# Earlier start of each block's first projection steps: evacuating two down-projection banks in every block, moved weight splits, a two-part gate sigmoid and a new order in the post-mix norm loop

A Trainium2 kernel in raw Bass, reviewed for correctness before it was run.

## The reference

~~~python
import math
import jax, jax.numpy as jnp
from jax import lax
import numpy as np
D_MODEL = 1024
BATCH = 1
SEQ = 2048
DEPTH = 1
DEC_BATCH = 1
DEC_SEQ = 32
PAST_LEN = 4096
CHUNK = 64
WINDOW = 128
WINDOW_CHUNKS = WINDOW // CHUNK
HEAD_DIM = 64
N_HEADS = D_MODEL // HEAD_DIM
N_KV_HEADS = max(1, N_HEADS // 8)
GROUP = N_HEADS // N_KV_HEADS
ATTN_WIDTH = N_HEADS * HEAD_DIM
KV_WIDTH = N_KV_HEADS * HEAD_DIM
CONV_CHANNELS = D_MODEL
CONV_WIDTH = 31
N_BRANCHES = 2
D_FF = ((8 * D_MODEL + 3 * 256 - 1) // (3 * 256)) * 256
N_BUCKETS = 32
MAX_DISTANCE = 128
EPS = 1e-6
NEG_INF = -1e30
IN_WIDTH = ATTN_WIDTH + 2 * KV_WIDTH + 2 * CONV_CHANNELS + N_BRANCHES * D_MODEL
kernel_name = "hybrid_swa_sink_conformer_conv_stream_step"
def rmsnorm(x, g):
    xf = x.astype(jnp.float32)
    y = xf * lax.rsqrt(jnp.mean(xf * xf, axis=-1, keepdims=True) + EPS)
    return (y * g.astype(jnp.float32)).astype(x.dtype)
def layernorm(x, g, b):
    xf = x.astype(jnp.float32)
    mu = jnp.mean(xf, axis=-1, keepdims=True)
    xc = xf - mu
    y = xc * lax.rsqrt(jnp.mean(xc * xc, axis=-1, keepdims=True) + EPS)
    return (y * g.astype(jnp.float32) + b.astype(jnp.float32)).astype(x.dtype)
def t5_bucket(rel):
    half = N_BUCKETS // 2
    max_exact = half // 2
    ret = jnp.where(rel > 0, half, 0)
    n = jnp.abs(rel)
    nf = jnp.maximum(n, 1).astype(jnp.float32)
    large = max_exact + (jnp.log(nf / max_exact) / math.log(MAX_DISTANCE / max_exact)
                         * (half - max_exact)).astype(jnp.int32)
    large = jnp.minimum(large, half - 1)
    return ret + jnp.where(n < max_exact, n, large)
def rel_bias(table, rel):
    b = table[t5_bucket(rel)].astype(jnp.float32)
    return jnp.transpose(b, (2, 0, 1)).reshape(N_KV_HEADS, GROUP, rel.shape[0], rel.shape[1])
def sink_attention(q, k, v, bias, valid, sink):
    scale = HEAD_DIM ** -0.5
    s = jnp.einsum('bcqkgd,bcjkd->bckgqj', q.astype(jnp.float32), k.astype(jnp.float32)) * scale + bias
    s = jnp.where(valid[None, :, None, None, None, :], s, NEG_INF)
    sk = sink.astype(jnp.float32).reshape(1, 1, N_KV_HEADS, GROUP, 1, 1)
    m = jnp.maximum(jnp.max(s, axis=-1, keepdims=True), sk)
    p = jnp.exp(s - m)
    denom = jnp.sum(p, axis=-1, keepdims=True) + jnp.exp(sk - m)
    o = jnp.einsum('bckgqj,bcjkd->bcqkgd', p / denom, v.astype(jnp.float32))
    return o.astype(q.dtype)
def split_projection(h, w_in):
    B, T = h.shape[0], h.shape[1]
    z = h @ w_in
    idx = [ATTN_WIDTH, ATTN_WIDTH + KV_WIDTH, ATTN_WIDTH + 2 * KV_WIDTH,
           ATTN_WIDTH + 2 * KV_WIDTH + CONV_CHANNELS, ATTN_WIDTH + 2 * KV_WIDTH + 2 * CONV_CHANNELS]
    q, k, v, u_a, u_b, gl = jnp.split(z, idx, axis=-1)
    q = q.reshape(B, T, N_KV_HEADS, GROUP, HEAD_DIM)
    k = k.reshape(B, T, N_KV_HEADS, HEAD_DIM)
    v = v.reshape(B, T, N_KV_HEADS, HEAD_DIM)
    u = u_a * jax.nn.sigmoid(u_b)
    g = jax.nn.sigmoid(gl).reshape(B, T, N_BRANCHES, D_MODEL)
    return q, k, v, u, g
def prompt_attention(q, k, v, table, sink):
    B, T = q.shape[0], q.shape[1]
    n_c = T // CHUNK
    pad = WINDOW_CHUNKS * CHUNK
    qb = q.reshape(B, n_c, CHUNK, N_KV_HEADS, GROUP, HEAD_DIM)
    def band(t):
        tp = jnp.pad(t, ((0, 0), (pad, 0), (0, 0), (0, 0)))
        tp = tp.reshape(B, n_c + WINDOW_CHUNKS, CHUNK, N_KV_HEADS, HEAD_DIM)
        return jnp.concatenate([tp[:, i:i + n_c] for i in range(WINDOW_CHUNKS + 1)], axis=2)
    J = (WINDOW_CHUNKS + 1) * CHUNK
    rel = jnp.arange(J)[None, :] - pad - jnp.arange(CHUNK)[:, None]
    key_pos = jnp.arange(n_c)[:, None] * CHUNK - pad + jnp.arange(J)[None, :]
    valid = key_pos >= 0
    o = sink_attention(qb, band(k), band(v), rel_bias(table, rel), valid, sink)
    return o.reshape(B, T, ATTN_WIDTH)
def sample_attention(q, k_all, v_all, table, sink):
    B, S = q.shape[0], q.shape[1]
    J = k_all.shape[1]
    rel = jnp.arange(J)[None, :] - WINDOW - jnp.arange(S)[:, None]
    valid = jnp.ones((1, J), dtype=bool)
    o = sink_attention(q[:, None], k_all[:, None], v_all[:, None], rel_bias(table, rel), valid, sink)
    return o.reshape(B, S, ATTN_WIDTH)
def conv_branch(u_hist, w_dw, b_dw, ln_g, ln_b, w_pw):
    rhs = w_dw.reshape(CONV_WIDTH, 1, CONV_CHANNELS).astype(u_hist.dtype)
    y = lax.conv_general_dilated(u_hist, rhs, window_strides=(1,), padding='VALID',
                                 dimension_numbers=('NWC', 'WIO', 'NWC'),
                                 feature_group_count=CONV_CHANNELS) + b_dw
    y = jax.nn.silu(layernorm(y, ln_g, ln_b))
    return y @ w_pw
def merge_and_ffn(x, attn, conv, g, w_out, g_post_mix, g_pre_ffn, w_ffn_gate, w_ffn_up, w_ffn_down, g_post_ffn):
    m = g[:, :, 0] * attn + g[:, :, 1] * conv
    x = x + rmsnorm(m @ w_out, g_post_mix)
    h = rmsnorm(x, g_pre_ffn)
    f = (jax.nn.silu(h @ w_ffn_gate) * (h @ w_ffn_up)) @ w_ffn_down
    return x + rmsnorm(f, g_post_ffn)
def setup_inputs(seed: int = 0) -> dict:
    key = jax.random.key(seed)
    ks = jax.random.split(key, 22)
    nrm = jax.random.normal
    f32 = jnp.float32
    return {
        "x_prompt": nrm(ks[0], (BATCH, SEQ, D_MODEL), f32),
        "x_sample": nrm(ks[1], (DEC_BATCH, DEC_SEQ, D_MODEL), f32),
        "cache_k": nrm(ks[2], (DEPTH, DEC_BATCH, WINDOW, N_KV_HEADS, HEAD_DIM), f32),
        "cache_v": nrm(ks[3], (DEPTH, DEC_BATCH, WINDOW, N_KV_HEADS, HEAD_DIM), f32),
        "state_conv": 0.5 * nrm(ks[4], (DEPTH, DEC_BATCH, CONV_WIDTH - 1, CONV_CHANNELS), f32),
        "rel_bias_table": 0.5 * nrm(ks[5], (N_BUCKETS, N_HEADS), f32),
        "attn_sink": 0.5 * nrm(ks[6], (DEPTH, N_HEADS), f32),
        "g_pre_mix": 1.0 + 0.1 * nrm(ks[7], (DEPTH, D_MODEL), f32),
        "w_in": nrm(ks[8], (DEPTH, D_MODEL, IN_WIDTH), f32) * D_MODEL ** -0.5,
        "w_dw": nrm(ks[9], (DEPTH, CONV_WIDTH, CONV_CHANNELS), f32) * CONV_WIDTH ** -0.5,
        "b_dw": 0.02 * nrm(ks[10], (DEPTH, CONV_CHANNELS), f32),
        "ln_g": 1.0 + 0.1 * nrm(ks[11], (DEPTH, CONV_CHANNELS), f32),
        "ln_b": 0.02 * nrm(ks[12], (DEPTH, CONV_CHANNELS), f32),
        "w_conv_out": nrm(ks[13], (DEPTH, CONV_CHANNELS, D_MODEL), f32) * CONV_CHANNELS ** -0.5,
        "w_out": nrm(ks[14], (DEPTH, D_MODEL, D_MODEL), f32) * D_MODEL ** -0.5,
        "g_post_mix": 1.0 + 0.1 * nrm(ks[15], (DEPTH, D_MODEL), f32),
        "g_pre_ffn": 1.0 + 0.1 * nrm(ks[16], (DEPTH, D_MODEL), f32),
        "w_ffn_gate": nrm(ks[17], (DEPTH, D_MODEL, D_FF), f32) * D_MODEL ** -0.5,
        "w_ffn_up": nrm(ks[18], (DEPTH, D_MODEL, D_FF), f32) * D_MODEL ** -0.5,
        "w_ffn_down": nrm(ks[19], (DEPTH, D_FF, D_MODEL), f32) * D_FF ** -0.5,
        "g_post_ffn": 1.0 + 0.1 * nrm(ks[20], (DEPTH, D_MODEL), f32),
    }
def reference(x_prompt, x_sample, cache_k, cache_v, state_conv, rel_bias_table, attn_sink,
              g_pre_mix, w_in, w_dw, b_dw, ln_g, ln_b, w_conv_out, w_out, g_post_mix,
              g_pre_ffn, w_ffn_gate, w_ffn_up, w_ffn_down, g_post_ffn):
    yp = x_prompt
    ys = x_sample
    kp_l, vp_l, cp_l, ks_l, vs_l, cs_l = [], [], [], [], [], []
    for l in range(DEPTH):
        h = rmsnorm(yp, g_pre_mix[l])
        q, k, v, u, g = split_projection(h, w_in[l])
        attn = prompt_attention(q, k, v, rel_bias_table, attn_sink[l])
        u_hist = jnp.pad(u, ((0, 0), (CONV_WIDTH - 1, 0), (0, 0)))
        conv = conv_branch(u_hist, w_dw[l], b_dw[l], ln_g[l], ln_b[l], w_conv_out[l])
        kp_l.append(k[:, -WINDOW:])
        vp_l.append(v[:, -WINDOW:])
        cp_l.append(u[:, -(CONV_WIDTH - 1):])
        yp = merge_and_ffn(yp, attn, conv, g, w_out[l], g_post_mix[l], g_pre_ffn[l],
                           w_ffn_gate[l], w_ffn_up[l], w_ffn_down[l], g_post_ffn[l])
        h = rmsnorm(ys, g_pre_mix[l])
        q, k, v, u, g = split_projection(h, w_in[l])
        k_all = jnp.concatenate([cache_k[l], k], axis=1)
        v_all = jnp.concatenate([cache_v[l], v], axis=1)
        attn = sample_attention(q, k_all, v_all, rel_bias_table, attn_sink[l])
        u_hist = jnp.concatenate([state_conv[l], u], axis=1)
        conv = conv_branch(u_hist, w_dw[l], b_dw[l], ln_g[l], ln_b[l], w_conv_out[l])
        ks_l.append(k_all[:, -WINDOW:])
        vs_l.append(v_all[:, -WINDOW:])
        cs_l.append(u_hist[:, -(CONV_WIDTH - 1):])
        ys = merge_and_ffn(ys, attn, conv, g, w_out[l], g_post_mix[l], g_pre_ffn[l],
                           w_ffn_gate[l], w_ffn_up[l], w_ffn_down[l], g_post_ffn[l])
    return (yp, ys, jnp.stack(kp_l), jnp.stack(vp_l), jnp.stack(cp_l),
            jnp.stack(ks_l), jnp.stack(vs_l), jnp.stack(cs_l))
_drawn_inputs = setup_inputs
def setup_inputs(seed=0):
    import zlib
    import numpy as np
    out = dict(_drawn_inputs(seed))
    spreads = {}
    factors = {'attn_sink': 8.0, 'ln_b': 3.53}
    for name, (base, spread) in spreads.items():
        noise = np.random.default_rng([zlib.crc32(name.encode()), seed]).standard_normal(out[name].shape)
        drawn = base * np.exp(spread * noise) if base else spread * noise
        out[name] = __import__('jax').numpy.asarray(drawn.astype(out[name].dtype))
    for name, factor in factors.items():
        out[name] = (out[name] * factor).astype(out[name].dtype)
    return out
~~~

## The kernel before

This version passed the check below.

Parts that the change does not touch are left out, as marked.

~~~python
from contextlib import ExitStack
import numpy as np
import concourse.bass as bass
from concourse import mybir
F32 = mybir.dt.float32
F32R = mybir.dt.float32r
ACT = mybir.ActivationFunctionType
ALU = mybir.AluOpType
P = 128
D = 1024
KT = D // P
HD = 64
NH = 16
FF = 2816
FT = FF // P
SEQ = 2048
S = 32
WIN = 128
TAPS = 31
HIST = TAPS - 1
T = 512
NB = SEQ // T
TX = T + S
UW = HIST + T + HIST + S
YW = UW - HIST
YS = T + HIST
WIN0 = TX - P
SR = P - S
NEG = -1e30
EPS = 1e-6
ND = 3 * P
KINDS = (["glu_b", "glu_a"] * KT + ["q"] * KT + ["k", "v"] + ["gate"] * 2 * KT + ["conv"] * KT
         + ["out"] * KT + ["ffn_gate", "ffn_up"] * FT + ["down"] * FT)
NS = len(KINDS)
S_Q = 2 * KT
S_K = S_Q + KT
S_A = S_K + 2
S_C = S_A + 2 * KT
S_W = S_C + KT
S_F = S_W + KT
S_D = S_F + 2 * FT
HALF_W = KT // 2
HALF_D = FT // 2
BY_ACT = ("glu_b", "q", "gate", "ffn_gate")
BY_DVE = ("glu_a", "k", "v", "conv", "ffn_up")
RAW = 3
UNITS = 4 * (T // P)
def build(nc, x_prompt, x_sample, w_stream, w_dw, gains, sink, table, onehot, ident, g_post,
# ... lines 49 to 51 left out
    with ctx:
# ... lines 53 to 130 left out
        PS = ctx.enter_context(nc.psum_tensor("PS", [P, 8, T], F32))
        toep_dram = nc.dram_tensor("toep_dram", [P, NH * ND], F32, kind="Internal").ap()
        def sem(name):
            return ctx.enter_context(nc.semaphore(name))
# ... lines 135 to 144 left out
        sq0_ok = sem("sq0_ok")
        pss_ok, prs_ok, pn_ok, stash_ok = sem("pss_ok"), sem("prs_ok"), sem("pn_ok"), sem("stash_ok")
        x1_in, gp_in, y_out = sem("x1_in"), sem("gp_in"), sem("y_out")
        qs_hi_ok, qs_lo_ok, qk_done, mx_ok, ttr_done = (sem("qs_hi_ok"), sem("qs_lo_ok"),
# ... lines 149 to 155 left out
        yn_ok, ahi_ok, afull_ok, alo_ok = sem("yn_ok"), sem("ahi_ok"), sem("afull_ok"), sem("alo_ok")
        sig_ok, ga_ok, m_ok, mhi_ok, mlo_ok = (sem("sig_ok"), sem("ga_ok"), sem("m_ok"),
                                               sem("mhi_ok"), sem("mlo_ok"))
        fhi_ok, flo_ok = sem("fhi_ok"), sem("flo_ok")
# ... lines 160 to 183 left out
        def norm_tile(b, tt, second):
# ... lines 185 to 187 left out
            return n + tt
        def post_tile(b, tt, second):
            return 8 * b + tiles(b) * second + tt
        U0 = [UNITS * b for b in range(NB)]
# ... lines 192 to 195 left out
        def zbank(b, s):
            if not ext(b):
                return s % 2
            return 0 if S_A <= s < S_C else 2 * (s % 2)
        def z(b, s):
            k = zbank(b, s)
            return PS[:, k:k + 2, 0:TX // 2] if ext(b) else PS[:, k:k + 1, 0:T]
        def over(b, t):
            return t.rearrange("p (a n) -> p a n", a=2 if ext(b) else 1)
        def tok0(b, tt):
            return WIN0 if tt == 4 else P * tt
        def rows(tt):
            return slice(SR, P) if tt == 4 else slice(0, P)
        def obank(b, half, tt):
            return (half * tiles(b) + tt) % 8
        def stashed(b, half, tt):
            return ext(b) and half == 0 and tt < 2
        def o_half(b, half, tt, second):
            if stashed(b, half, tt):
                return (ostash_d if second else ostash_w)[rows(tt), tt, :]
            return PS[rows(tt), obank(b, half, tt), :]
        def pair(b, tt, second):
            if not second:
                k = 4 + 2 * (tt % 2)
                return k, k + 1
            if ext(b):
                k = 2 * (tt % 4)
                return k, k + 1
            return tt, tt + 4
        def split_step(b, s):
            g = G(b, s) + 1
            if s == S_F:
                return None
            return g if g < NB * NS else None
        def s0_at(s, b):
            if ext(b):
                return None, None, None
            n, k = tiles(b + 1), s - S_D
            start = k // 2 if k % 2 == 0 and k // 2 < n else None
            trans = (k - 1) // 2 if k % 2 == 1 and (k - 1) // 2 < n else None
            out = (k - 2) // 2 if k >= 2 and k % 2 == 0 and (k - 2) // 2 < n else None
            return start, trans, out
        def post_order(b):
            n = tiles(b)
            if ext(b):
                first, lags, count = [(tt, None, None, None) for tt in range(n)], (2 * n, 0, 1, 2), n + 2
            else:
                first, lags, count = [], (0, 2, 3, 4), n + 4
            return first + [tuple(i - lag if 0 <= i - lag < n else None for lag in lags)
                            for i in range(count)]
        def up_out(eng, b, kp):
            eng.wait_ge(z_dve, by_dve(b, S_F + 2 * (2 * kp + 1) + 1))
        def s0_loads(b, tt):
            n = norm_tile(b, tt, 0)
# ... lines 250 to 253 left out
        NCONV = KT * TAPS
        assert sum(conv_ops(s) for s in range(NS)) >= NCONV
        @block.sync
        def _(sp):
# ... lines 258 to 276 left out
            def store_y(b):
                m = post_tile(b, tiles(b) - 1, 1)
                sp.wait_ge(pn_ok, m + 1)
                sp.dma_start(y_prompt[b * T:(b + 1) * T, :].rearrange("(t p) d -> p t d", p=P),
                             x1[:, 0:4, :]).then_inc(y_out, 16)
                if ext(b):
                    sp.dma_start(y_sample, x1[SR:P, 4, :]).then_inc(y_out, 16)
            load_x(0, 0)
            for dst, src in ((ident_sb, ident), (gn, gains), (dw, w_dw), (sink_sb, sink),
# ... lines 286 to 301 left out
            for b in range(NB):
                for s in range(NS):
# ... lines 304 to 324 left out
                    if s == S_W:
                        sp.wait_ge(w_used, G(b, S_W))
                        sp.dma_start(x1[:, 0:4, :], x_prompt[b * T:(b + 1) * T, :]
                                     .rearrange("(t p) d -> p t d", p=P)).then_inc(x1_in, 16)
                        if ext(b):
                            sp.dma_start(x1[SR:P, 4, :], x_sample).then_inc(x1_in, 16)
                            sp.wait_ge(u_saved, NB + 1)
                            sp.dma_start(conv_p, u_hist[:]).then_inc(win_out, 16)
                            sp.dma_start(conv_s, u_new[:]).then_inc(win_out, 16)
                    if not ext(b) and s >= S_D - 1:
                        k = s + 1 - S_D
                        if k % 2 == 0 and k // 2 < tiles(b + 1):
                            load_x(b + 1, k // 2)
# ... lines 338 to 341 left out
        def _(pool):
            links = [0]
            def link(ins):
                links[0] += 1
                ins.then_inc(pool_chain, 1)
                pool.wait_ge(pool_chain, links[0])
            def split_lo(g):
                if g is None:
                    return
                pool.wait_ge(w_hi_ok, g + 1)
                if g >= 2:
                    pool.wait_ge(w_used, g - 1)
                nc.gpsimd.tensor_tensor(w_lo[:, g % 2, :], w_raw[:, g % RAW, :],
                                        w_hi[:, g % 2, :].bitcast(F32), ALU.subtract).then_inc(w_lo_ok, 1)
            def inv_rms(b, tt, second):
                n = norm_tile(b, tt, second)
                c = n % 4
                pool.wait_ge(ss_ok, n + 1)
                if n >= 4:
                    pool.wait_ge(hs_ok, n - 3)
                link(nc.gpsimd.tensor_scalar(rstd[:, c:c + 1], ssq[:, c:c + 1], 1.0 / D, EPS,
                                             ALU.mult, ALU.add))
                nc.gpsimd.tensor_tensor(rstd[:, c:c + 1], rstd[:, c:c + 1], neghalf[:, c:c + 1],
                                        ALU.pow).then_inc(rs_ok, 1)
            def post_inv_rms(b, tt, second):
                m = post_tile(b, tt, second)
                c = tt
                pool.wait_ge(pss_ok, m + 1)
                if m > tt:
                    pool.wait_ge(pn_ok, m - tt)
                link(nc.gpsimd.tensor_tensor(prs[:, c, :], pss[:, tt, 0:1], pss[:, tt, 1:2], ALU.add))
                link(nc.gpsimd.tensor_scalar(prs[:, c, :], prs[:, c, :], 1.0 / D, EPS,
# ... lines 374 to 383 left out
            nc.gpsimd.memset(pss[:], 1.0).then_inc(setup_ok, 1)
            pool.wait_ge(setup_ok, 8)
            for tt in range(4):
                inv_rms(0, tt, 0)
            split_lo(0)
            for b in range(NB):
                for s in range(NS):
                    split_lo(split_step(b, s))
                    if S_A <= s < S_C:
                        i = s - S_A
                        for n in [i] if i < 15 else range(i, units(b)):
                            pool.wait_ge(rl_ok, U0[b] + n + 1)
                            nc.gpsimd.tensor_tensor(p[:], p[:], rl.unsqueeze(2).broadcast_to([P, 4, 2 * P]),
                                                    ALU.mult).then_inc(p_ok, 1)
                    if s == S_C:
                        pool.wait_ge(sig_ok, b + 1)
                        pool.wait_ge(o_out, (U0[b] + units(b)) // 2)
                        for t in range(KT):
                            nc.gpsimd.tensor_tensor(gates[:, t, 0:cols(b)], gates[:, t, 0:cols(b)],
                                                    q[:, t, 0:cols(b)], ALU.mult).then_inc(ga_ok, 1)
                    if s == S_F - 1:
                        for tt in range(tiles(b)):
                            post_inv_rms(b, tt, 0)
                        for tt in range(tiles(b)):
                            inv_rms(b, tt, 1)
                            if tt == 2:
                                split_lo(G(b, S_F + 1))
                    if s >= S_D:
                        start, _, _ = s0_at(s, b)
                        if start is not None:
                            inv_rms(b + 1, start, 0)
                for tt in range(tiles(b)):
                    post_inv_rms(b, tt, 1)
        @block.tensor
        def _(pe):
            def weights(g):
                pe.wait_ge(w_lo_ok, g + 1)
            def transpose_tile(b, tt, second):
                n = norm_tile(b, tt, second)
                pe.wait_ge(hs_ok, n + 1)
                if not second and tt >= 2:
                    pe.wait_ge(hf_ok, n - 1)
                if second and ext(b):
                    pe.wait_ge(pn_ok, post_tile(b, 4, 0) + 1)
                    if tt == 4:
                        pe.wait_ge(hf_ok, n - 3)
# ... lines 430 to 450 left out
            def first_ffn_steps(b, parts):
                for s in (S_F, S_F + 1):
                    weights(G(b, s))
                for (c0, n, off), tt in parts:
                    pe.wait_ge(hlo_ok, norm_tile(b, tt, 1) + 1)
                    for s in (S_F, S_F + 1):
                        g, k0 = G(b, s), zbank(b, s)
                        out = PS[:, k0 + off[0], off[1]:off[1] + n]
# ... lines 459 to 465 left out
                            last.then_inc(w_used, 1)
            def token_major(b, s, s0, x_hi, x_lo, kts, n_half):
                g, half, i = G(b, s), (s - s0) // n_half, (s - s0) % n_half
                weights(g)
                for kk in range(2):
                    for tt in range(tiles(b)):
                        t0 = tok0(b, tt)
                        out = PS[:, obank(b, half, tt), :]
                        hi, lo = x_hi[:, kts[kk], t0:t0 + P], x_lo[:, kts[kk], t0:t0 + P]
                        wk = [w[:, g % 2, kk * T:(kk + 1) * T] for w in (w_hi, w_lo)]
                        first, last_k = i == 0 and kk == 0, i == n_half - 1 and kk == 1
                        if ext(b) and half == 1 and first and tt >= 3:
                            pe.wait_ge(stash_ok, 2 * (s0 == S_D) + tt - 2)
                        nc.tensor.matmul(out, hi, wk[0], start=first, stop=False)
                        nc.tensor.matmul(out, hi, wk[1], start=False, stop=False)
                        last = nc.tensor.matmul(out, lo, wk[0], start=False, stop=last_k)
                last.then_inc(w_used, 1)
            def values_of(b, s):
                g, k0 = G(b, s), zbank(b, s)
                weights(g)
                result_out(pe, b, s - 2)
                for tt in range(tiles(b)):
                    t0, out = tok0(b, tt), PS[:, k0 + tt // 4, (tt % 4) * P:(tt % 4 + 1) * P]
                    for k in range(KT):
                        hi, lo = h_hi[:, k, t0:t0 + P], h_lo[:, k, t0:t0 + P]
# ... lines 491 to 557 left out
            pe.wait_ge(const_in, 16 * 8)
            nc.tensor.matmul(PS[0:NH, 0, 0:ND], table_sb[:], onehot_sb[:], start=True,
                             stop=True).then_inc(toep_mm, 1)
            pe.wait_ge(setup_ok, 8)
            for tt in range(4):
                transpose_tile(0, tt, 0)
            pe.wait_ge(toep_sb, 1)
            for b in range(NB):
                ypieces = [(0, T, 0)] + ([(YS, S, 1)] if ext(b) else [])
                for s in range(NS):
                    if s == 0:
                        pe.wait_ge(hlo_ok, norm_tile(b, tiles(b) - 1, 0) + 1)
                    if s < 2 and b:
                        pe.wait_ge(pn_ok, post_tile(b - 1, 2 * s + 1 if ext(b) else s, 1) + 1)
                    if s < S_A - 1:
                        feature_major(b, s, h_hi, h_lo, groups(b))
                    elif s == S_A - 1:
                        values_of(b, s)
                    elif s < S_C:
                        i = s - S_A
                        if i == 0:
                            result_out(pe, b, S_A - 1)
                            result_out(pe, b, S_A - 2)
                            if b:
                                pe.wait_ge(pn_ok, post_tile(b - 1, tiles(b - 1) - 1, 1) + 1)
                        scores(b, i)
                        if i:
# ... lines 585 to 595 left out
                    elif s < S_W:
# ... lines 597 to 600 left out
                        feature_major(b, s, act_hi, act_lo, ypieces)
                    elif s < S_F:
                        i = (s - S_W) % HALF_W
                        pe.wait_ge(mlo_ok, b * KT + 2 * i + 2)
# ... lines 605 to 608 left out
                        token_major(b, s, S_W, h_hi, h_lo, (2 * i, 2 * i + 1), HALF_W)
                        if s == S_F - 1:
                            for tt in range(tiles(b)):
                                transpose_tile(b, tt, 1)
                            if ext(b):
                                pe.wait_ge(hlo_ok, norm_tile(b, tiles(b) - 1, 1) + 1)
                            else:
                                first_ffn_steps(b, (((0, T // 2, (0, 0)), 1), ((T // 2, T // 2, (0, T // 2)), 3)))
                    elif s < S_D:
                        if s >= S_F + 2 or ext(b):
                            feature_major(b, s, h_hi, h_lo, groups(b))
                    else:
                        dd = s - S_D
                        if s == S_D:
                            result_out(pe, b, S_D - 1)
                            result_out(pe, b, S_D - 2)
                        if dd == HALF_D and not ext(b):
                            pe.wait_ge(hf_ok, norm_tile(b + 1, tiles(b + 1) - 1, 0) + 1)
                        pe.wait_ge(flo_ok, b * FT + dd + 1)
                        token_major(b, s, S_D, f_hi[:, dd % 2], f_lo[:, dd % 2], (0, 1), HALF_D)
                        _, trans, _ = s0_at(s, b)
                        if trans is not None:
                            transpose_tile(b + 1, trans, 0)
        @block.scalar
        def _(act):
            A = nc.scalar.activation
            def split_hi(g):
                if g is None:
                    return
                act.wait_ge(raw_in[g % RAW], 16 * (g // RAW + 1))
# ... lines 639 to 641 left out
            def sum_squares(b, tt, second):
                n, r = norm_tile(b, tt, second), rows(tt)
                if second:
                    act.wait_ge(pn_ok, post_tile(b, tt, 0) + 1)
                    src = x1[r, tt, :]
                else:
                    act.wait_ge(xs_in[n % 2], 16 * s0_loads(b, tt))
# ... lines 649 to 653 left out
                if second:
                    act.wait_ge(pss_ok, post_tile(b, 0, 1))
                    act.wait_ge(ss_ok, n)
                    squares = tmp[r, :, 0:T]
# ... lines 658 to 662 left out
                n = norm_tile(b, tt, second)
                t0, r0 = (T, SR) if tt == 4 else (P * tt, 0)
                act.wait_ge(hf_ok, n + 1)
                A(h_hi[:, :, t0:t0 + P - r0], xs[n % 2][:].rearrange("p (c t) -> p c t", c=KT)[:, :, r0:P],
                  ACT.Copy).then_inc(hhi_ok, 1)
            def first_squares(b, second):
                for tt in range(tiles(b)):
                    m, r = post_tile(b, tt, second), rows(tt)
                    if tt == 0:
                        if m:
                            act.wait_ge(prs_ok, m)
                        act.wait_ge(z_dve, by_dve(b, S_D - 1 if second else S_W - 1))
                        if ext(b):
                            act.wait_ge(stash_ok, 2 * second + 2)
                    if m:
                        act.wait_ge(sq0_ok, m)
                    A(tmp[r, 0, 0:T], o_half(b, 0, tt, second), ACT.Square,
                      accum_out=pss[r, tt, 0:1]).then_inc(sq0_ok, 1)
            def post_squares(b, tt, second):
                m, r = post_tile(b, tt, second), rows(tt)
                if m >= 1:
                    act.wait_ge(pss_ok, m)
                A(tmp[r, 1, 0:T], o_half(b, 1, tt, second), ACT.Square,
                  accum_out=pss[r, tt, 1:2]).then_inc(pss_ok, 1)
            def stash(b, second):
                for tt in range(2):
                    A((ostash_d if second else ostash_w)[:, tt, :], PS[:, obank(b, 0, tt), :],
                      ACT.Copy).then_inc(stash_ok, 1)
            def query_hi(b, n):
                gu, tt, hh = U0[b] + n, n // 4, n // 2 % 2
                if gu:
                    act.wait_ge(qk_done, gu)
                act.wait_ge(z_act, by_act(b, S_K - 1))
                if tt == 4:
                    act.wait_ge(o_out, gu // 2 - 1)
                A(qs_hi[:], q[:, 4 * hh:4 * hh + 4, tok0(b, tt):tok0(b, tt) + P],
                  ACT.Copy).then_inc(qs_hi_ok, 1)
            def output(b, n):
                gu, tt, hh = U0[b] + n, n // 4, n // 2 % 2
# ... lines 702 to 731 left out
            A(v_hi[:, 6, 0:3:2, :], ckv[:, 1, :].rearrange("p (a d) -> p a d", a=2),
              ACT.Copy).then_inc(cache_hi, 1)
            split_hi(0)
            for b in range(NB):
                c = cols(b)
                yw = YW if ext(b) else T
                pieces = [slice(0, T)] + ([slice(YS, YW)] if ext(b) else [])
                for s in range(NS):
                    split_hi(split_step(b, s))
                    r = s - 1
                    kind = KINDS[r] if r >= 0 else None
                    if kind in BY_ACT + ("k", "v"):
                        act.wait_ge(w_used, G(b, r) + 1)
                    if kind == "glu_b":
                        if r == 0 and b:
                            act.wait_ge(pss_ok, post_tile(b, 0, 0))
                        if r >= 4:
                            act.wait_ge(z_dve, by_dve(b, r - 3))
                        A(over(b, tmp[:, r // 2 % 2, 0:c]), z(b, r), ACT.Sigmoid).then_inc(z_act, 1)
                    if kind == "q":
                        A(over(b, q[:, r - S_Q, 0:c]), z(b, r), ACT.Copy,
# ... lines 753 to 761 left out
                    if kind == "gate":
                        A(over(b, gates[:, r - S_A, 0:c]), z(b, r), ACT.Copy).then_inc(z_act, 1)
                    if kind == "ffn_gate":
                        if r - S_F >= 4:
                            act.wait_ge(z_dve, by_dve(b, r - 3))
                        A(over(b, tmp[:, (r - S_F) // 2 % 2, 0:c]), z(b, r), ACT.Silu).then_inc(z_act, 1)
                    if S_A <= s < S_C:
                        i = s - S_A
# ... lines 770 to 778 left out
                                query_hi(b, n + 1)
                        if i == 15:
                            probs_hi(b, units(b) - 1)
                            output(b, units(b) - 1)
                    if s == S_C:
                        if not ext(b):
                            for kx in (k_hi, k_lo):
                                A(kx[:, 0:P], kx[:, T:T + P].bitcast(F32), ACT.Copy)
                            for vx in (v_hi, v_lo):
                                ins = A(vx[:, 0, 0:3:2, :], vx[:, 4, 0:3:2, :].bitcast(F32), ACT.Copy)
                            ins.then_inc(hist_ok, 1)
                        act.wait_ge(z_act, by_act(b, S_C - 1))
                        A(gates[:, :, 0:c], gates[:, :, 0:c], ACT.Sigmoid).then_inc(sig_ok, 1)
                        for k in range(KT):
                            act.wait_ge(yc_ok, b * KT + k + 1)
                            if k >= 2:
                                act.wait_ge(var_acc, b * KT + k - 1)
                            A(sq[k % 2][:, 0:yw], y[:, k, 0:yw], ACT.Square).then_inc(sq_ok, 1)
                        act.wait_ge(var_ok, b + 1)
                        for piece in pieces:
                            ins = A(rs_bc[:, piece], rs_bc[:, piece], ACT.Sqrt)
                        ins.then_inc(std_ok, 1)
                        for k in range(KT):
                            act.wait_ge(yn_ok, b * KT + k + 1)
                            args = dict(bias=gn[:, 4, k:k + 1], scale=gn[:, 3, k:k + 1])
                            A(act_hi[:, k, 0:yw], y[:, k, 0:yw], ACT.Silu, **args)
                            A(y[:, k, 0:yw], y[:, k, 0:yw], ACT.Silu, **args).then_inc(afull_ok, 1)
                    if kind == "conv":
                        t = r - S_C
                        act.wait_ge(m_ok, b * KT + t + 1)
                        A(h_hi[:, t, 0:c], gates[:, t, 0:c], ACT.Copy).then_inc(mhi_ok, 1)
                    if ext(b) and s == S_W + HALF_W:
                        act.wait_ge(w_used, G(b, s))
                        stash(b, 0)
                    if s == S_W + HALF_W + 1:
                        act.wait_ge(w_used, G(b, s - 1))
                        first_squares(b, 0)
                    if s == S_F - 1:
                        act.wait_ge(w_used, G(b, s) + 1)
                        for tt in range(tiles(b)):
                            post_squares(b, tt, 0)
                        for _, norm, out, _ in post_order(b):
                            if norm == 2:
                                split_hi(G(b, S_F + 1))
                            if norm is not None:
                                sum_squares(b, norm, 1)
                            if out is not None:
                                normed_hi(b, out, 1)
                    if S_D - 1 <= s < NS - 1:
                        dd = s + 1 - S_D
                        kp = dd % HALF_D
                        up_out(act, b, kp)
                        if dd >= 2:
                            act.wait_ge(w_used, G(b, S_D + dd - 2) + 1)
                        A(f_hi[:, dd % 2, :, 0:c], f[:, 2 * kp:2 * kp + 2, 0:c], ACT.Copy).then_inc(fhi_ok, 1)
                    if ext(b) and s == S_D + HALF_D:
                        act.wait_ge(w_used, G(b, s))
                        stash(b, 1)
                    if s == S_D + HALF_D + 1:
                        act.wait_ge(w_used, G(b, s - 1))
                        first_squares(b, 1)
                    if s >= S_D:
                        start, _, out = s0_at(s, b)
                        if out is not None:
                            normed_hi(b + 1, out, 0)
                        if start is not None:
                            sum_squares(b + 1, start, 0)
                act.wait_ge(w_used, G(b, NS - 1) + 1)
                for tt in range(tiles(b)):
                    post_squares(b, tt, 1)
        @block.vector
        def _(dve):
            links = [0]
            def link(ins):
                links[0] += 1
                ins.then_inc(dve_chain, 1)
                dve.wait_ge(dve_chain, links[0])
            TT, STT = nc.vector.tensor_tensor, nc.vector.scalar_tensor_tensor
            def conv(b, first, count):
                n = YW if ext(b) else T
                for o in range(first, min(first + count, NCONV)):
# ... lines 860 to 870 left out
            def scale_rows(b, tt, second):
                n, r = norm_tile(b, tt, second), rows(tt)
                dve.wait_ge(rs_ok, n + 1)
                if second:
                    dve.wait_ge(hlo_ok, n - 1)
                src = x1[r, tt, :] if second else xs[n % 2][r, :]
                nc.vector.tensor_scalar(xs[n % 2][r, :], src, rstd[r, n % 4:n % 4 + 1], None,
                                        ALU.mult).then_inc(hs_ok, 1)
            def gains_in(b, tt, second):
# ... lines 880 to 887 left out
            def normed_lo(b, tt, second):
# ... lines 889 to 891 left out
                TT(h_lo[:, :, t0:t0 + P - r0], xs[n % 2][:].rearrange("p (c t) -> p c t", c=KT)[:, :, r0:P],
                   h_hi[:, :, t0:t0 + P - r0].bitcast(F32), ALU.subtract).then_inc(hlo_ok, 1)
            def residual(b, tt, second):
                m, r = post_tile(b, tt, second), rows(tt)
                if tt == 0 and not second:
                    dve.wait_ge(gp_in, 16 * (b + 1))
                    dve.wait_ge(x1_in, 16 * (b + 1 + ext(b)))
                dve.wait_ge(prs_ok, m + 1)
                o = [o_half(b, half, tt, second) for half in range(2)]
                for half in range(2):
                    ins = STT(o[half], o[half], prs[r, tt, :], gp[r, second, half * T:(half + 1) * T],
                              ALU.mult, ALU.mult)
                link(ins)
                for half in range(2):
                    part = x1[r, tt, half * T:(half + 1) * T]
                    ins = TT(part, part, o[half], ALU.add)
                ins.then_inc(pn_ok, 1)
            def query_lo(b, n):
                gu, tt, hh = U0[b] + n, n // 4, n // 2 % 2
# ... lines 911 to 913 left out
            def score_max(b, n):
# ... lines 915 to 924 left out
                dve.wait_ge(ttr_done, 4 * gu + 4)
                link(nc.vector.tensor_scalar(nmx, mx, -1.0, None, ALU.mult))
                head = KT * kv + 4 * hh
                TT(es_in, sink_sb[:, head:head + 4], nmx, ALU.add).then_inc(mx_ok, 1)
# ... lines 929 to 953 left out
            for b in range(NB):
# ... lines 955 to 957 left out
                for s in range(NS):
                    r = s - 1
                    kind = KINDS[r] if r >= 0 else None
                    if kind in BY_DVE:
                        dve.wait_ge(w_used, G(b, r) + 1)
# ... lines 963 to 1033 left out
                    if s == S_C:
# ... lines 1035 to 1047 left out
                        for piece, off in pieces:
                            n = piece.stop - piece.start
                            ins = nc.vector.tensor_scalar(rs_bc[:, piece], PS[:, 6 + off, 0:n], EPS, None,
                                                          ALU.add)
                        ins.then_inc(var_ok, 1)
# ... lines 1053 to 1056 left out
                        for kk in range(KT + 2):
                            if kk < KT:
                                for piece, off in pieces:
                                    ins = TT(y[:, kk, piece], y[:, kk, piece], rs_bc[:, piece], ALU.mult)
                                ins.then_inc(yn_ok, 1)
                            if kk >= 2:
                                k = kk - 2
                                dve.wait_ge(afull_ok, b * KT + k + 1)
                                TT(act_lo[:, k, 0:yw], y[:, k, 0:yw], act_hi[:, k, 0:yw].bitcast(F32),
                                   ALU.subtract).then_inc(alo_ok, 1)
                    if kind == "conv":
                        t, k0 = r - S_C, zbank(b, r)
                        dve.wait_ge(sig_ok, b + 1)
                        if ext(b):
                            TT(gates[:, KT + t, T:TX], gates[:, KT + t, T:TX], PS[:, k0 + 1, 0:S], ALU.mult)
                        TT(gates[:, KT + t, 0:T], gates[:, KT + t, 0:T], PS[:, k0, :], ALU.mult).then_inc(z_dve, 1)
                        dve.wait_ge(z_dve, by_dve(b, r))
                        dve.wait_ge(ga_ok, b * KT + t + 1)
                        TT(gates[:, t, 0:c], gates[:, t, 0:c], gates[:, KT + t, 0:c], ALU.add).then_inc(m_ok, 1)
                        for tt in [t - 1] if 0 < t < KT - 1 else [t - 1, t] if t else []:
                            dve.wait_ge(mhi_ok, b * KT + tt + 1)
                            dve.wait_ge(m_ok, b * KT + tt + 1)
                            TT(h_lo[:, tt, 0:c], gates[:, tt, 0:c], h_hi[:, tt, 0:c].bitcast(F32),
                               ALU.subtract).then_inc(mlo_ok, 1)
                    if s == S_F - 1:
                        for post, norm, out, lo in post_order(b):
                            if post is not None:
                                residual(b, post, 0)
                            if lo is not None:
                                normed_lo(b, lo, 1)
                            if norm is not None:
                                scale_rows(b, norm, 1)
                            if out is not None:
                                gains_in(b, out, 1)
                    if kind == "ffn_up":
                        j = (r - S_F) // 2
                        dve.wait_ge(z_act, by_act(b, r))
                        TT(over(b, f[:, j, 0:c]), z(b, r), over(b, tmp[:, j % 2, 0:c]), ALU.mult).then_inc(z_dve, 1)
                    if S_D - 1 <= s < NS - 1:
                        dd = s + 1 - S_D
                        kp = dd % HALF_D
                        up_out(dve, b, kp)
                        dve.wait_ge(fhi_ok, b * FT + dd + 1)
                        TT(f_lo[:, dd % 2, :, 0:c], f[:, 2 * kp:2 * kp + 2, 0:c],
                           f_hi[:, dd % 2, :, 0:c].bitcast(F32), ALU.subtract).then_inc(flo_ok, 1)
                    if s >= S_D:
                        start, _, out = s0_at(s, b)
                        if out is not None:
                            gains_in(b + 1, out, 0)
                        if start is not None:
                            scale_rows(b + 1, start, 0)
                        if out is not None:
                            normed_lo(b + 1, out, 0)
                for tt in range(tiles(b)):
                    residual(b, tt, 1)
def _bucket_onehot():
    rel = np.arange(ND) - (2 * P - 1)
    half, exact = 16, 8
    n = np.abs(rel)
    nf = np.maximum(n, 1).astype(np.float32)
    large = exact + (np.log(nf / np.float32(exact)) / np.float32(np.log(128 / exact))
                     * np.float32(half - exact)).astype(np.int32)
    bucket = np.where(rel > 0, half, 0) + np.where(n < exact, n, np.minimum(large, half - 1))
    return (np.arange(32)[:, None] == bucket[None, :]).astype(np.float32)
def _steps(w_in, w_conv_out, w_out, w_gate, w_up, w_down):
    pairs = np.arange(D).reshape(2, KT, HD).transpose(1, 0, 2).reshape(D)
# ... lines 1123 to 1141 left out
_OUTS = [("y_prompt", (SEQ, D)), ("y_sample", (S, D)), ("k_win_p", (P, P)), ("v_win_p", (P, P)),
         ("conv_p", (P, KT, HIST)), ("k_win_s", (P, P)), ("v_win_s", (P, P)), ("conv_s", (P, KT, HIST))]
def kernel(x_prompt, x_sample, cache_k, cache_v, state_conv, rel_bias_table, attn_sink, g_pre_mix,
# ... lines 1145 to 1169 left out
    for name, a in ins.items():
        arrays[f"in_{name}"] = np.ascontiguousarray(a)
        args.append(nc.dram_tensor(f"in_{name}", a.shape, F32, kind="ExternalInput").ap())
    for name, shape in _OUTS:
        args.append(nc.dram_tensor(f"out_{name}", shape, F32, kind="ExternalOutput").ap())
# ... lines 1175 to 1183 left out
~~~

## The change

The change closes the PE gap between one 512-token block and the next. Every block now copies half 0 of its first two down-projection tiles out of PSUM banks 0 and 1, using the idle fifth tile of `x1` outside the last block. The next block's steps 0 and 1 (in block 3 only step 0) can then start before the final residual, and the weights for step 1 are split ahead of the closing squares. The gate sigmoid is cut in two so that layernorm work on ACT starts sooner, and DVE's post-mix loop runs the norm stages ahead of the next residual.

~~~diff
--- before.py
+++ after.py
@@ -207,13 +207,17 @@
         def rows(tt):
             return slice(SR, P) if tt == 4 else slice(0, P)
         def obank(b, half, tt):
             return (half * tiles(b) + tt) % 8
-        def stashed(b, half, tt):
-            return ext(b) and half == 0 and tt < 2
+        def stash_of(b, second):
+            if ext(b):
+                return ostash_d if second else ostash_w
+            return x1[:, 4, :].rearrange("p (t n) -> p t n", t=2) if second else None
+        def stashes(b, second):
+            return 2 * b + 2 * ext(b) * second + 2
         def o_half(b, half, tt, second):
-            if stashed(b, half, tt):
-                return (ostash_d if second else ostash_w)[rows(tt), tt, :]
+            if half == 0 and tt < 2 and stash_of(b, second) is not None:
+                return stash_of(b, second)[rows(tt), tt, :]
             return PS[rows(tt), obank(b, half, tt), :]
         def pair(b, tt, second):
             if not second:
                 k = 4 + 2 * (tt % 2)
@@ -223,9 +227,9 @@
                 return k, k + 1
             return tt, tt + 4
         def split_step(b, s):
             g = G(b, s) + 1
-            if s == S_F:
+            if s == S_F or (s == 0 and b):
                 return None
             return g if g < NB * NS else None
         def s0_at(s, b):
             if ext(b):
@@ -395,9 +399,9 @@
                             pool.wait_ge(rl_ok, U0[b] + n + 1)
                             nc.gpsimd.tensor_tensor(p[:], p[:], rl.unsqueeze(2).broadcast_to([P, 4, 2 * P]),
                                                     ALU.mult).then_inc(p_ok, 1)
                     if s == S_C:
-                        pool.wait_ge(sig_ok, b + 1)
+                        pool.wait_ge(sig_ok, 2 * b + 1)
                         pool.wait_ge(o_out, (U0[b] + units(b)) // 2)
                         for t in range(KT):
                             nc.gpsimd.tensor_tensor(gates[:, t, 0:cols(b)], gates[:, t, 0:cols(b)],
                                                     q[:, t, 0:cols(b)], ALU.mult).then_inc(ga_ok, 1)
@@ -411,8 +415,10 @@
                     if s >= S_D:
                         start, _, _ = s0_at(s, b)
                         if start is not None:
                             inv_rms(b + 1, start, 0)
+                if not ext(b):
+                    split_lo(G(b + 1, 1))
                 for tt in range(tiles(b)):
                     post_inv_rms(b, tt, 1)
         @block.tensor
         def _(pe):
@@ -474,9 +480,9 @@
                         hi, lo = x_hi[:, kts[kk], t0:t0 + P], x_lo[:, kts[kk], t0:t0 + P]
                         wk = [w[:, g % 2, kk * T:(kk + 1) * T] for w in (w_hi, w_lo)]
                         first, last_k = i == 0 and kk == 0, i == n_half - 1 and kk == 1
                         if ext(b) and half == 1 and first and tt >= 3:
-                            pe.wait_ge(stash_ok, 2 * (s0 == S_D) + tt - 2)
+                            pe.wait_ge(stash_ok, stashes(b, s0 == S_D) - 4 + tt)
                         nc.tensor.matmul(out, hi, wk[0], start=first, stop=False)
                         nc.tensor.matmul(out, hi, wk[1], start=False, stop=False)
                         last = nc.tensor.matmul(out, lo, wk[0], start=False, stop=last_k)
                 last.then_inc(w_used, 1)
@@ -566,10 +572,12 @@
                 ypieces = [(0, T, 0)] + ([(YS, S, 1)] if ext(b) else [])
                 for s in range(NS):
                     if s == 0:
                         pe.wait_ge(hlo_ok, norm_tile(b, tiles(b) - 1, 0) + 1)
-                    if s < 2 and b:
-                        pe.wait_ge(pn_ok, post_tile(b - 1, 2 * s + 1 if ext(b) else s, 1) + 1)
+                    if s == 0 and b:
+                        pe.wait_ge(stash_ok, stashes(b - 1, 1))
+                    if s == 1 and ext(b):
+                        pe.wait_ge(pn_ok, post_tile(b - 1, 3, 1) + 1)
                     if s < S_A - 1:
                         feature_major(b, s, h_hi, h_lo, groups(b))
                     elif s == S_A - 1:
                         values_of(b, s)
@@ -671,10 +679,10 @@
                     if tt == 0:
                         if m:
                             act.wait_ge(prs_ok, m)
                         act.wait_ge(z_dve, by_dve(b, S_D - 1 if second else S_W - 1))
-                        if ext(b):
-                            act.wait_ge(stash_ok, 2 * second + 2)
+                        if stash_of(b, second) is not None:
+                            act.wait_ge(stash_ok, stashes(b, second))
                     if m:
                         act.wait_ge(sq0_ok, m)
                     A(tmp[r, 0, 0:T], o_half(b, 0, tt, second), ACT.Square,
                       accum_out=pss[r, tt, 0:1]).then_inc(sq0_ok, 1)
@@ -685,9 +693,9 @@
                 A(tmp[r, 1, 0:T], o_half(b, 1, tt, second), ACT.Square,
                   accum_out=pss[r, tt, 1:2]).then_inc(pss_ok, 1)
             def stash(b, second):
                 for tt in range(2):
-                    A((ostash_d if second else ostash_w)[:, tt, :], PS[:, obank(b, 0, tt), :],
+                    A(stash_of(b, second)[:, tt, :], PS[:, obank(b, 0, tt), :],
                       ACT.Copy).then_inc(stash_ok, 1)
             def query_hi(b, n):
                 gu, tt, hh = U0[b] + n, n // 4, n // 2 % 2
                 if gu:
@@ -787,9 +795,9 @@
                             for vx in (v_hi, v_lo):
                                 ins = A(vx[:, 0, 0:3:2, :], vx[:, 4, 0:3:2, :].bitcast(F32), ACT.Copy)
                             ins.then_inc(hist_ok, 1)
                         act.wait_ge(z_act, by_act(b, S_C - 1))
-                        A(gates[:, :, 0:c], gates[:, :, 0:c], ACT.Sigmoid).then_inc(sig_ok, 1)
+                        A(gates[:, 0:KT, 0:c], gates[:, 0:KT, 0:c], ACT.Sigmoid).then_inc(sig_ok, 1)
                         for k in range(KT):
                             act.wait_ge(yc_ok, b * KT + k + 1)
                             if k >= 2:
                                 act.wait_ge(var_acc, b * KT + k - 1)
@@ -797,8 +805,9 @@
                         act.wait_ge(var_ok, b + 1)
                         for piece in pieces:
                             ins = A(rs_bc[:, piece], rs_bc[:, piece], ACT.Sqrt)
                         ins.then_inc(std_ok, 1)
+                        A(gates[:, KT:2 * KT, 0:c], gates[:, KT:2 * KT, 0:c], ACT.Sigmoid).then_inc(sig_ok, 1)
                         for k in range(KT):
                             act.wait_ge(yn_ok, b * KT + k + 1)
                             args = dict(bias=gn[:, 4, k:k + 1], scale=gn[:, 3, k:k + 1])
                             A(act_hi[:, k, 0:yw], y[:, k, 0:yw], ACT.Silu, **args)
@@ -830,9 +839,9 @@
                         up_out(act, b, kp)
                         if dd >= 2:
                             act.wait_ge(w_used, G(b, S_D + dd - 2) + 1)
                         A(f_hi[:, dd % 2, :, 0:c], f[:, 2 * kp:2 * kp + 2, 0:c], ACT.Copy).then_inc(fhi_ok, 1)
-                    if ext(b) and s == S_D + HALF_D:
+                    if s == S_D + HALF_D:
                         act.wait_ge(w_used, G(b, s))
                         stash(b, 1)
                     if s == S_D + HALF_D + 1:
                         act.wait_ge(w_used, G(b, s - 1))
@@ -843,8 +852,10 @@
                             normed_hi(b + 1, out, 0)
                         if start is not None:
                             sum_squares(b + 1, start, 0)
                 act.wait_ge(w_used, G(b, NS - 1) + 1)
+                if not ext(b):
+                    split_hi(G(b + 1, 1))
                 for tt in range(tiles(b)):
                     post_squares(b, tt, 1)
         @block.vector
         def _(dve):
@@ -1065,9 +1076,9 @@
                                 TT(act_lo[:, k, 0:yw], y[:, k, 0:yw], act_hi[:, k, 0:yw].bitcast(F32),
                                    ALU.subtract).then_inc(alo_ok, 1)
                     if kind == "conv":
                         t, k0 = r - S_C, zbank(b, r)
-                        dve.wait_ge(sig_ok, b + 1)
+                        dve.wait_ge(sig_ok, 2 * b + 2)
                         if ext(b):
                             TT(gates[:, KT + t, T:TX], gates[:, KT + t, T:TX], PS[:, k0 + 1, 0:S], ALU.mult)
                         TT(gates[:, KT + t, 0:T], gates[:, KT + t, 0:T], PS[:, k0, :], ALU.mult).then_inc(z_dve, 1)
                         dve.wait_ge(z_dve, by_dve(b, r))
@@ -1079,16 +1090,16 @@
                             TT(h_lo[:, tt, 0:c], gates[:, tt, 0:c], h_hi[:, tt, 0:c].bitcast(F32),
                                ALU.subtract).then_inc(mlo_ok, 1)
                     if s == S_F - 1:
                         for post, norm, out, lo in post_order(b):
-                            if post is not None:
-                                residual(b, post, 0)
                             if lo is not None:
                                 normed_lo(b, lo, 1)
                             if norm is not None:
                                 scale_rows(b, norm, 1)
                             if out is not None:
                                 gains_in(b, out, 1)
+                            if post is not None:
+                                residual(b, post, 0)
                     if kind == "ffn_up":
                         j = (r - S_F) // 2
                         dve.wait_ge(z_act, by_act(b, r))
                         TT(over(b, f[:, j, 0:c]), z(b, r), over(b, tmp[:, j % 2, 0:c]), ALU.mult).then_inc(z_dve, 1)
~~~

## The check

The check is the build for the chip, then a run in the instruction-level simulator with its race detector on. The run must end, and the outputs must be finite and agree with the reference within bounds. The ways it can end:

A. it passes
B. a data race: two accesses to the same memory (SBUF, PSUM or DRAM) that nothing orders, a PSUM bank conflict among them
C. a semaphore race: a wait that different increments can meet, or an increment or clear that is not ordered with a wait and can change what the wait sees
D. deadlock or hang: instructions wait on each other for ever, whether the build finds the cycle, the simulator stops, or the run times out
E. NaN or inf turns up in an output or on the way
F. wrong values: finite, but they differ from the reference by more than the check allows
G. a read of memory that was never written or still holds another tile's data, or an access out of bounds
H. the build refuses the kernel: no space, an operand or instruction that the hardware rules do not allow, or a check of the builder such as low-precision accumulation
I. the chip stops the program with an error

## The review, before the run

Riskiest first. `ext(b)` is taken to be block 3 only, with 5 tiles there and 4 elsewhere.

**PSUM banks 0 and 1 across the block edge.** In blocks 0–2, `obank` puts half 0 in banks 0–3 and half 1 in banks 4–7. `stash(b, 1)` runs after `act.wait_ge(w_used, G(b, s))` at `S_D + HALF_D`, so all 11 half-0 steps are done. After that, `first_squares` and `residual` reach tiles 0 and 1 of half 0 only through `o_half`, which now returns the stash.

PE's step 0 waits for `stashes(b - 1, 1)`, so banks 0 and 1 have no reader left. Meanwhile the residuals and `post_squares` touch only banks 2–7. The Trainium skill's PSUM page calls for ordering by bank and quadrant, and these banks are disjoint.

Block 3's step 1 writes banks 2 and 3. It waits for `post_tile(2, 3, 1) + 1` = 24, the last residual of block 2. Other banks still wait for all of `pn_ok` at `S_A`.

**`stash_ok` counts.** ACT alone increments it, giving 2, 4, 6 after blocks 0–2, then 8 and 10 in block 3. `stashes` gives 2, 4, 6, then 8 and 10. In `token_major`, `stashes - 4 + tt` gives 7 and 8, then 9 and 10, one per freed bank (0, then 1).

**`x1[:, 4, :]` as stash.**
- The row is 1024 wide, so the rearrange gives [128, 2, 512].
- `store_y` and the prompt load use `x1[:, 0:4, :]`, which is disjoint.
- The sample DMA into `x1[SR:P, 4, :]` waits for `w_used >= G(3, S_W)`. PE got there only after `pn_ok` reached 24, so block 2's DVE accesses are finished. ACT's reads precede those through `sq0_ok`, `pss_ok` and `prs_ok`.
- A later `stash` into the same bytes follows the previous residual by the same `pn_ok` → PE → `w_used` path.
- Block 3 itself keeps `ostash_w` and `ostash_d`.

**Moved splits.** `split_step` skips `s == 0` for b > 0. Both ACT and Pool issue `G(b + 1, 1)` after `G(b + 1, 0)` and before `G(b + 1, 2)`, so `w_hi_ok` and `w_lo_ok` still count by g. Slot g % 2 was last used by step `G(b, NS - 1)`. Pool's `w_used >= g - 1` and ACT's preceding `w_used` wait cover exactly that. Block 0 keeps its own step-1 split.

**Possible cycle.** `post_squares` now stands behind `raw_in` for `G(b + 1, 1)`. If SP entered `store_y(b)`, which waits on `pn_ok`, before issuing that load, the kernel would hang. The raw slot is free once `G(b, NS - 2)` is split. With three raw slots the load should be issued well before the store, but those SP lines are not shown. This place deserves the least trust.

**Sigmoid halves.** `sig_ok` counts 2b+1, then 2b+2. Pool touches only `gates[:, 0:KT]` after the first. DVE's conv products read the upper half after the second. The second sigmoid sits after `std_ok` and waits on nothing new, so LN cannot close a cycle with it.

**DVE loop order, blocks 0–2.** Iteration i runs lo(i-4), norm(i-2), out(i-3), residual(i).
- norm(i-2) needs residual(i-2), two iterations earlier.
- The `hlo_ok >= n - 1` wait needs lo(i-4), issued just before.
- Pool computes all four `prs` before any second `inv_rms`, so residual(3) is not starved.
- ACT's sum_squares(2) follows normed_hi(0), which needs gains_in(0), reached at i=3. It also needs residual(2), reached at i=2.
- The transposes use banks tt and tt+4, after residual(tt).
- In block 3 the residuals come first in separate entries, so nothing changes.

**Numerics and operands.** The stash is an fp32 ACT Copy. For tiles 0 and 1 the residual's SBUF operands all start at partition 0, and no new memory is allocated. `tmp` reuse stays on ACT in program order. DVE work of the next block follows the residuals in its own stream.

Chances: A 79%, B 6%, C 2%, D 7%, E 1%, F 2%, G 1%, H 1%, I 1%.

Forecast: A

## The result

The version passed the check.

## Which parts matter

Each of these was run through the same check:

- the change without its part at lines 399 to 478 (from `pool.wait_ge(sig_ok, b + 1)`) of the kernel before: failed with a data race ("RaceCondition: Single-core race (core 0) / READ(gates_68) without proper synchronization with prior op WRITE(gates_68) which is Pool instruction #269, but this READ is only synchronized with Pool instructions through #267. / Prior Instruction I-1880 :  PL TensorTensor wait:S[o_out]>=16 out=[dt.float32@gates_68_set:[[8704, 128], [1, 512]]] in=[dt.float32@gates_68_set:[[8704, 128], [1, 512]], dt.float32@q_69_set:[[4352, 128], [1, 512]]] op=AluOpType.mult  update:S[ga_ok]++1")
- the change without its part at lines 570 to 676 (from `if s < 2 and b:`) of the kernel before: failed with a data race ("RaceCondition: Single-core race (core 0) / READ(x1_60) without proper synchronization with prior op WRITE(x1_60) which is Activation instruction #371, but this READ is only synchronized with Activation instructions through #368. / Prior Instruction I-22586 : ACT Activation wait:S[w_used]>=113 out=[dt.float32@x1_60_set+4096:[[5120, 128], [1, 512]]] in=[dt.float32@PS_set:[[4096, 128], [1, 512]], 0, 1, 0] func=ActivationFunctionType.Copy  update:S[stash_ok]++1")
- the change without its part at lines 689 to 801 (from `A((ostash_d if second else ostash_w)[:, tt, :], PS[:, obank(b, 0, tt),`) of the kernel before: deadlocked ("DeadlockException: Deadlock detected! / simulate(): machine quiescent with 42 timeline(s) still parked — deadlock: /   core 0 I-1389: parked on SemWait { wait: SyncWait { sync_type: semaphore, id: 103, ant_name: Some("w_hi_ok"), wait_mode: sem_ge_imm, wait_value: Some(46), wait_reg: None }, receive_overhead_ns: 8 }")

## Why

The counts below use `NS` = 124, `S_C` = 42, `S_D` = 102 and `HALF_D` = 11. Block 3 is the extended one.

**`sig_ok`, first half.** ACT now increments it twice a block. Pool's `pool.wait_ge(sig_ok, 2 * b + 1)` therefore needs 1, 3, 5 and 7.

The run with the Pool wait back at `b + 1` shows the slip. In block 1 it asks for 2, which block 0's two sigmoids have already supplied. The write in the message waits for `o_out` >= 16. That is (16 + 16) // 2, so it is block 1's first gate product, on `gates[:, 0, 0:512]`. The message names no reader. ACT's sigmoid over the lower half, no longer ahead of Pool, fits. That part also held the block-end `split_lo` and PE's new `stash_ok` count, which the run does not judge.

**`sig_ok`, second half.** DVE waits `dve.wait_ge(sig_ok, 2 * b + 2)` before its conv products. In the run without the second sigmoid, with the first one back over all the gates, block 0 delivers only 1 of the 2. That part also held the new target of `stash`, which the run does not judge.

In code order:
- ACT at trip s = 43 waits for `m_ok` >= 1 before reaching `split_hi(45)` at the top of s = 44.
- DVE at s = 43 stands at the `sig_ok` wait, ahead of the `m_ok` increment.
- Pool at the top of s = 44 waits for `w_hi_ok` >= 46, which is the split of g = 45.

So Pool waits for ACT, ACT for DVE, and DVE for an increment that does not exist. The printed park on 46 agrees. The other parked timelines are not printed.

**The stash in `x1`, written and read by ACT.** `stash(b, 1)` copies bank 0 into `x1[:, 4, 0:512]`, and `first_squares` reads it one trip later. Both are ACT work, and program order is not enough. The unchanged `act.wait_ge(w_used, G(b, s - 1))` at s = 114 asks, in block 0, for 113, the value the stash already waited for, so it orders nothing new. The order comes from `act.wait_ge(stash_ok, stashes(b, second))`, now applied in every block for the second norm.

The run without that line and without PE's new step-0 and step-1 waits, which belong to the same part, failed on exactly this write: `w_used` >= 113, `x1` offset 4096, source PS offset 0. That is tile 0 of block 0's stash. The reader is unnamed, but tile 0's Square is the first reader in code order. The Trainium skill's page "VectorE: DVE Perf Modes" reports stale same-engine reads without a semaphore, a ScalarE case among them.

**Banks 0 and 1 across the edge.** PE's step 0 waits `pe.wait_ge(stash_ok, stashes(b - 1, 1))`, for 2, 4 and 6. After the copies, `o_half` sends tiles 0 and 1 of half 0 to the stash, so the squares and residuals touch banks 2 to 7 only. Block 3's step 1 writes banks 2 and 3 and waits for `pn_ok` >= 24, the last residual of block 2. A `stash` left with `if ext(b)` would leave step 0 short of its count. That slip was not run.

**Reuse of `x1[:, 4, :]`.** In blocks 0 to 2 `store_y` takes tiles 0 to 3 only. Block 3's sample load waits for `w_used`, which PE reaches after `pn_ok` has counted all of block 2's residuals.

**Moved weight splits.** `split_step` drops s = 0 for b > 0, and the block ends of 0, 1 and 2 supply those three splits. The slot g % 2 was last read by step `G(b, NS - 1)`, and ACT's preceding wait covers it.

**DVE order.** In blocks 0 to 2 norm(i-2) runs two iterations after its residual. Pool finishes all four `post_inv_rms` before any second `inv_rms`, so residual(3) waits on nothing later.

No run isolates the moved splits, the PE bank wait or the DVE order. Only the whole version's pass and the shown code support them. The SP loads that feed the moved split are in left-out lines.

## On a chip

The pass says nothing of speed: the cut gate sigmoid now puts a `Sqrt` between two `Sigmoid` activations, and the Trainium skill's page "ScalarE: Activation LUTs" places those anchors in different table sets and charges about 2.66 µs for each switch. Whether the earlier start at the block edge outweighs that, and how the chip's `Sqrt` and `Silu` tables affect the error, is not shown.

## The review in hindsight

The forecast was right. It was decided by working the counts per block: `stash_ok` at 2, 4, 6, 8, 10 and "`sig_ok` counts 2b+1, then 2b+2". Two of the runs with a part left out broke on `sig_ok`.

There is one real gap. The review followed the `x1` stash to PE, the DMA and the residual, but never named what orders ACT's copy into the stash against ACT's own Square of it. The run without that part raced on this very write. The line `act.wait_ge(stash_ok, stashes(b, second))` closes it and deserved a sentence. "`tmp` reuse stays on ACT in program order" rests on the same weak ground; among the shown waits, those on `sq0_ok`, `pss_ok`, `ss_ok`, `z_dve` and `w_used` order it.

The place it trusted least, `split_hi(G(b + 1, 1))` ahead of the closing squares, did not hang.

## What to carry to other kernels

When one increment per trip becomes two, rewrite every waiter's formula and test it at trip 1: an old count may already be met there, which is a race if nothing else orders the two accesses, while a new count without its second increment is a hang. When results move to a new buffer that the same engine writes and then reads, look for a semaphore between the two. Program order was not accepted here.
